# A change to a kernel

A Trainium2 kernel in Tile for eight cores. Each change is traced through the code before it is run; then its result is given, and at the end why.

## The inputs

From the reference program:

~~~python
D_MODEL = 1024
BATCH = 1
SEQ = 256
DEPTH = 2
HEAD_DIM = 64
ROPE_THETA = 10000.0
NORM_EPS = 1e-6
N_BRANCH = 4
BRANCH_W = 4 * HEAD_DIM
A_HEADS = 4
A_BLOCK = 256
A_TOPK = 3
B_HEADS = 4
B_CMP_LEN = 32
B_CMP_STRIDE = 16
B_CMP_HIDDEN = 256
B_SLC_LEN = 64
B_SLC_TOPN = 16
B_WINDOW = 512
C_HEADS = 4
D_HEADS = 4
D_PATTERNS = ((128, 1), (512, 4), (2048, 16))
GATHER_QBLOCK = 32
DENSE_QBLOCK = 128
IN_SIZES = (
    BRANCH_W, BRANCH_W, BRANCH_W, BRANCH_W,
    BRANCH_W, 6 * HEAD_DIM, BRANCH_W, 3 * B_HEADS,
    3 * BRANCH_W, BRANCH_W,
    3 * len(D_PATTERNS) * D_HEADS * HEAD_DIM, BRANCH_W,
    N_BRANCH * D_MODEL,
)
IN_WIDTH = sum(IN_SIZES)
kernel_name = 'hybrid_moba_nsa_stickbreak_dilated'
_drawn_inputs = setup_float32
def setup_float32(seed: int = 0) -> dict:
    key = jax.random.key(0)
    ks = jax.random.split(key, 9)
    f32 = jnp.float32
    x = jax.random.normal(ks[0], (BATCH, SEQ, D_MODEL), f32)
    norm_w = 1.0 + 0.02 * jax.random.normal(ks[1], (DEPTH, D_MODEL), f32)
    w_in = jax.random.normal(ks[2], (DEPTH, D_MODEL, IN_WIDTH), f32) * D_MODEL ** -0.5
    nsa_cmp_pos = 0.02 * jax.random.normal(ks[3], (DEPTH, 2, B_CMP_LEN, HEAD_DIM), f32)
    nsa_cmp_w1 = jax.random.normal(ks[4], (DEPTH, 2, B_CMP_LEN * HEAD_DIM, B_CMP_HIDDEN), f32) * (B_CMP_LEN * HEAD_DIM) ** -0.5
    nsa_cmp_w2 = jax.random.normal(ks[5], (DEPTH, 2, B_CMP_HIDDEN, HEAD_DIM), f32) * B_CMP_HIDDEN ** -0.5
    w_up = jax.random.normal(ks[6], (DEPTH, N_BRANCH, BRANCH_W, D_MODEL), f32) * BRANCH_W ** -0.5
    w_out = jax.random.normal(ks[7], (DEPTH, D_MODEL, D_MODEL), f32) * D_MODEL ** -0.5
    final_norm_w = 1.0 + 0.02 * jax.random.normal(ks[8], (D_MODEL,), f32)
    return {'x': x, 'norm_w': norm_w, 'w_in': w_in, 'nsa_cmp_pos': nsa_cmp_pos,
            'nsa_cmp_w1': nsa_cmp_w1, 'nsa_cmp_w2': nsa_cmp_w2, 'w_up': w_up,
            'w_out': w_out, 'final_norm_w': final_norm_w}
def setup_float32(seed=0):
    import zlib
    import numpy as np
    out = dict(_drawn_inputs(seed))
    spreads = {}
    factors = {'norm_w': 4.807, 'nsa_cmp_pos': 8.0, 'final_norm_w': 2.994}
    for name, (base, spread) in spreads.items():
        noise = np.random.default_rng([zlib.crc32(name.encode()), seed]).standard_normal(out[name].shape)
        drawn = base * np.exp(spread * noise) if base else spread * noise
        out[name] = __import__('jax').numpy.asarray(drawn.astype(out[name].dtype))
    for name, factor in factors.items():
        out[name] = (out[name] * factor).astype(out[name].dtype)
    return out
def setup_inputs():
    return {k: jnp.asarray(v).astype(jnp.bfloat16) for k, v in setup_float32(0).items()}
~~~

## The kernel

This version passes the check below.

~~~python
import numpy as np
import ml_dtypes
import concourse.bass as bass
from concourse import mybir
AX = ("core_a", "core_b", "hbm")
BF = mybir.dt.bfloat16
F32 = mybir.dt.float32
HF = mybir.dt.float16
ALU = mybir.AluOpType
ACTF = mybir.ActivationFunctionType
X = mybir.AxisListType.X
XY = mybir.AxisListType.XY
NEG = -1e30
EPS = 1e-6
def input_shard_spec():
    return {
        "w_up": (None, None, None, AX),
        "w_out": (None, None, AX),
        "final_norm_w": (AX,),
    }
def _bf_consts():
    q = np.arange(128)[:, None]
    k = np.arange(128)[None, :]
    ident = np.eye(128, dtype=np.float32)
    rot = np.zeros((128, 128), np.float32)
    for h in range(2):
        for d in range(32):
            rot[h * 64 + d + 32, h * 64 + d] = -1.0
            rot[h * 64 + d, h * 64 + d + 32] = 1.0
    neg = lambda ok: np.where(ok, 0.0, NEG).astype(np.float32)
    causal = k <= q
    masks = [
        neg(causal),
        neg(k >= q),
        neg(causal & ((q - k) % 4 == 0)),
        neg((q - k) % 4 == 0),
        neg(causal & ((q - k) % 16 == 0)),
        neg((q - k) % 16 == 0),
        neg(k < q),
    ]
    j = np.arange(128)[:, None]
    upper = (j >= k).astype(np.float32)
    ones = np.ones((128, 128), np.float32)
    kk = np.arange(128)[:, None]
    qq = np.arange(128)[None, :]
    nm = np.where(kk < qq, -1.0, 0.0).astype(np.float32)
    return np.concatenate([ident, rot, *masks, upper, ones, nm, -ones, nm], axis=1).astype(ml_dtypes.bfloat16)
def _rope_consts():
    half = 32
    inv = (np.float32(10000.0) ** (-np.arange(half, dtype=np.float32) / np.float32(half))).astype(np.float32)
    ang = np.arange(256, dtype=np.float32)[None, :] * inv[np.arange(128) % 32][:, None]
    return np.concatenate([np.cos(ang), np.sin(ang)], axis=1).astype(np.float16)
def _f32_consts():
    starts = np.arange(15) * 16
    tok = np.arange(256).reshape(2, 128).T
    vis = (starts[None, None, :] + 31) <= tok[:, :, None]
    add = np.where(vis, 0.0, NEG).astype(np.float32).reshape(128, 30)
    v01 = vis.astype(np.float32).reshape(128, 30)
    ident = np.eye(128, dtype=np.float32)
    ones = np.ones((128, 128), np.float32)
    return np.concatenate([add, v01, ident, ones, 2.0 * ident], axis=1).astype(np.float32)
def _flags():
    lo = (np.arange(128) < 64).astype(np.float32)
    hi = 1.0 - lo
    z = np.zeros(128, np.float32)
    o = np.ones(128, np.float32)
    t0 = [o, o, hi, z, z, z, lo, o]
    t1 = [hi, hi, o, o, 0.125 * lo, lo, z, z]
    return np.stack([np.stack(t0, 1), np.stack(t1, 1)], 0).reshape(256, 8).astype(np.float32)
T_GROUPS = [
    ((0, 64), 1932), ((1024, 64), 2956),
    ((256, 64), 2188), ((1408, 0), 3724),
    ((1024, 64), 3212), ((1536, 0), 3468),
    ((1280, 0), 3980), ((1344, 0), 4236),
]
N_GROUPS = [
    ((512, 64), 2444), ((1472, 0), 4492), ((1600, 0), 4748), ((1600, 0), 5004),
    ((768, 64), 2700), ((1664, 64), 5260),
]
def kernel(tc, ins, outs):
    nc = tc.nc
    out = outs[0]
    G8 = [list(range(8))]
    pid = nc.partition_id()
    typ = nc.snap(pid % 2)
    cb = nc.inline_tensor(_bf_consts(), name="cb_tab")
    cf = nc.inline_tensor(_f32_consts(), name="cf_tab")
    cg = nc.inline_tensor(_flags(), name="cg_tab")
    cr = nc.inline_tensor(_rope_consts(), name="cr_tab")
    w_in, nw, pos, w1, w2 = (ins[k] for k in ("w_in", "norm_w", "nsa_cmp_pos", "nsa_cmp_w1", "nsa_cmp_w2"))
    w_up, w_out, fnw, xin = ins["w_up"], ins["w_out"], ins["final_norm_w"], ins["x"]
    from contextlib import ExitStack
    ET = mybir.EngineType
    with ExitStack() as st:
        cp = st.enter_context(tc.sbuf_pool(name="cp", bufs=1))
        wp = st.enter_context(tc.sbuf_pool(name="wp", bufs=1))
        ap = st.enter_context(tc.sbuf_pool(name="ap", bufs=2))
        aq = st.enter_context(tc.sbuf_pool(name="aq", bufs=1))
        pa = st.enter_context(tc.psum_pool(name="pa", bufs=8))
        st.enter_context(tc.manual_schedule(engines={ET.PE, ET.DVE, ET.Activation, ET.SP}))
        def psum(shape, dt=F32):
            return pa.tile(shape, dt, name="a", tag="a")
        xn = cp.tile([128, 2, 1024], BF, name="xn")
        for t in range(2):
            nc.sync.dma_start(out=xn[:, t, :], in_=xin[0, t * 128:t * 128 + 128, :])
        warm = cp.tile([128, 8], F32, name="warm")
        nc.gpsimd.memset(warm[:], 0.0)
        nc.scalar.activation(warm[:], warm[:], ACTF.Tanh)
        onest = cp.tile([128, 128], BF, name="onest")
        nc.gpsimd.memset(onest[:], 1.0)
        ones = onest[:]
        pw = psum([128, 128])
        for _ in range(43):
            nc.tensor.matmul(pw[:], ones, ones, start=True, stop=True)
        spid = nc.sync.partition_id()
        s_t = nc.sync.snap(spid % 2)
        s_i = nc.sync.snap(spid // 2)
        s_i64 = nc.sync.snap(s_i * 64)
        s_it = nc.sync.snap(s_i64 * s_t)
        v_i8 = nc.vector.snap((nc.vector.partition_id() // 2) * 8)
        def off(g):
            (b0, s0), b1 = g
            e = s_t * (b1 - b0) + b0
            if s0 == 64:
                return e + s_i64
            return e + s_it
        FL = cp.tile([128, 8], F32, name="FL")
        nc.sync.dma_start(out=FL[:], in_=cg[bass.ds(s_t * 128, 128), :])
        CS = cp.tile([128, 2, 256], HF, name="CS")
        nc.scalar.dma_start(out=CS[:].rearrange("p a b -> p (a b)"), in_=cr[:, :])
        CB = cp.tile([128, 256], BF, name="CB")
        nc.scalar.dma_start(out=CB[:], in_=cb[:, 0:256])
        NW = cp.tile([128, 8], BF, name="NW")
        nc.scalar.dma_start(out=NW[:], in_=nw[0, :].rearrange("(k p) -> p k", p=128))
        WT, WN, WM, W1, W2, WU, WO, PE_T = [], [], [], [], [], [], [], []
        for l in range(2):
            WT.append([wp.tile([128, 8, 128], BF, name=f"WT{l}{n}") for n in range(4)])
            WN.append(wp.tile([128, 8, 400], BF, name=f"WN{l}"))
            W1.append(wp.tile([128, 8, 256], BF, name=f"W1{l}"))
            PE_T.append(wp.tile([128, 8], BF, name=f"PE{l}"))
            W2.append(wp.tile([128, 2, 2, 64], BF, name=f"W2{l}"))
            WM.append([wp.tile([128, 8, 128], BF, name=f"WM{l}{b}") for b in range(4)])
            WU.append(wp.tile([128, 4, 2, 128], BF, name=f"WU{l}"))
            WO.append(wp.tile([128, 8, 128], BF, name=f"WO{l}"))
        def gate_on(tile_el, src_el):
            if src_el is not None:
                nc.gpsimd.tensor_copy(tile_el, src_el)
        def load_T(l, n, after=None):
            gate_on(WT[l][n][0:1, 0, 0:128:64], after)
            for h in range(2):
                nc.sync.dma_start(out=WT[l][n][:, :, h * 64:h * 64 + 64],
                                  in_=w_in[l, :, bass.ds(off(T_GROUPS[2 * n + h]), 64)].rearrange("(k p) c -> p k c", p=128))
        def load_W1(l, after=None):
            for kv in range(2):
                gate_on(W1[l][kv * 64:kv * 64 + 1, 0, 0:2], None if after is None else after[kv * 64:kv * 64 + 1, 0, 0:2])
            for kv in range(2):
                nc.sync.dma_start(out=PE_T[l][kv * 64:kv * 64 + 64, :], in_=pos[l, kv, bass.ds(s_i * 8, 8), :].rearrange("s d -> d s"))
            for kv in range(2):
                nc.sync.dma_start(out=W1[l][kv * 64:kv * 64 + 64, :, :], in_=w1[l, kv, bass.ds(s_i * 512, 512), :].rearrange("(s d) h -> d s h", d=64))
        def load_N(l, gs, after=None):
            t = WN[l]
            gate_on(t[0:1, 0, gs[0] * 64:gs[0] * 64 + 2], after)
            for n in gs:
                nc.sync.dma_start(out=t[:, :, n * 64:n * 64 + 64], in_=w_in[l, :, bass.ds(off(N_GROUPS[n]), 64)].rearrange("(k p) c -> p k c", p=128))
            if 4 in gs:
                nc.sync.dma_start(out=t[:, :, 384:393], in_=w_in[l, :, bass.ds(s_i + 1920, 9)].rearrange("(k p) c -> p k c", p=128))
        def load_W2(l, after=None):
            gate_on(W2[l][0:1, 0, 0, 0:2], after)
            for kv in range(2):
                nc.sync.dma_start(out=W2[l][:, kv, :, :], in_=w2[l, kv, :, :].rearrange("(h p) d -> p h d", p=128))
        def load_M(l, after=None):
            gate_on(WM[l][0][0:1, 0, 0:2], after)
            for b in range(4):
                nc.sync.dma_start(out=WM[l][b][:], in_=w_in[l, :, bass.ds(spid * 128 + (5516 + b * 1024), 128)].rearrange("(k p) c -> p k c", p=128))
        def load_U(l):
            for b in range(4):
                h0 = (b % 2) * 64
                nc.sync.dma_start(out=WU[l][h0:h0 + 64, :, b // 2, :], in_=w_up[l, b, :, :].rearrange("(i p) c -> p i c", p=64))
        def load_O(l, after=None):
            gate_on(WO[l][0:1, 0, 0:2], after)
            nc.sync.dma_start(out=WO[l][:], in_=w_out[l, :, :].rearrange("(k p) c -> p k c", p=128))
        load_T(0, 3)
        load_W1(0)
        load_T(0, 0)
        load_T(0, 1)
        CM = cp.tile([128, 8 * 128], BF, name="CM")
        nc.sync.dma_start(out=CM[:], in_=cb[:, 256:10 * 128])
        load_T(0, 2)
        load_N(0, (4, 5, 0, 1, 2, 3))
        load_W2(0)
        CF = cp.tile([128, 60 + 384], F32, name="CF")
        nc.sync.dma_start(out=CF[:], in_=cf[:, :])
        xsl = cp.tile([128, 2, 128], BF, name="xsl")
        nc.sync.dma_start(out=xsl[:], in_=xin[0, :, bass.ds(spid * 128, 128)].rearrange("(t p) d -> p t d", p=128))
        load_M(0)
        load_U(0)
        NW1 = cp.tile([128, 1], BF, name="NW1")
        nc.sync.dma_start(out=NW1[:], in_=nw[1, bass.ds(spid * 128, 128)].unsqueeze(1))
        FNW = cp.tile([128, 128], BF, name="FNW")
        nc.sync.dma_start(out=FNW[:], in_=fnw[:].partition_broadcast(128))
        nw1h = cp.tile([128, 1], F32, name="nw1h")
        nc.gpsimd.tensor_scalar(nw1h[:], NW1[:], 0.5, None, ALU.mult)
        ident = CB[:, 0:128]
        rot = CB[:, 128:256]
        mk = lambda n: CM[:, n * 128:n * 128 + 128]
        upper = mk(7)
        nmt = cp.tile([128, 384], BF, name="nmt")
        nc.gpsimd.memset(nmt[:, 128:256], -1.0)
        for c in (0, 2):
            nc.gpsimd.tensor_scalar(nmt[:, c * 128:c * 128 + 128], upper, -1.0, None, ALU.add)
        nmask = nmt[:]
        addm = CF[:, 0:30]
        vis01 = CF[:, 30:60]
        identf = CF[:, 60:188]
        onesf = CF[:, 188:316]
        ident2 = CF[:, 316:444]
        QZ = []
        for n in range(4):
            z = cp.tile([128, 256], HF, name=f"QZ{n}")
            nc.gpsimd.memset(z[:], 0.0)
            QZ.append(z)
        Vn = []
        T3 = []
        for l in range(2):
            v = cp.tile([128, 2, 4, 65], HF, name=f"Vn{l}")
            nc.gpsimd.memset(v[:], 1.0)
            Vn.append(v)
            v = cp.tile([128, 272], HF, name=f"T3{l}")
            nc.gpsimd.memset(v[:], 0.0)
            T3.append(v)
        vcx = cp.tile([15, 65], HF, name="vcx")
        nc.gpsimd.memset(vcx[:], 1.0)
        eps4 = cp.tile([128, 1], F32, name="eps4")
        nc.gpsimd.memset(eps4[:], 4.0 * EPS)
        mhalf = cp.tile([128, 2], F32, name="mhalf")
        nc.gpsimd.memset(mhalf[:], -0.5)
        def rms_rstd(ss, n, sc, eps):
            v = cp.tile([128, 2], F32, name=f"var{n}")
            if eps is None:
                nc.vector.tensor_scalar(v[:], ss[:], sc, EPS, ALU.mult, ALU.add)
            else:
                nc.vector.tensor_add(v[:], ss[:], eps[:])
            r = cp.tile([128, 2], F32, name=f"rstd{n}")
            nc.gpsimd.tensor_tensor(r[:], v[:], mhalf[:], ALU.pow)
            h = cp.tile([128, 2], F32, name=f"rstdh{n}")
            nc.gpsimd.tensor_scalar(h[:], r[:], 0.5, None, ALU.mult)
            return r, h
        def bcast_diag(r, n, dt=F32):
            dgs = []
            for t in range(2):
                dg = cp.tile([128, 128], dt, name=f"dgb{n}{t}")
                nc.vector.tensor_scalar(dg[:], ident if dt == HF else identf, r[:, t:t + 1], None, ALU.mult)
                dgs.append(dg)
            return dgs
        def bcast_mm(dgs, n):
            b = cp.tile([128, 256], F32, name=f"rb{n}")
            p = psum([128, 256])
            for t in range(2):
                nc.tensor.matmul(p[:, t * 128:t * 128 + 128], ones if dgs[t].dtype == HF else onesf, dgs[t][:], start=(t == 0), stop=(t == 1))
            nc.scalar.copy(b[:], p[:])
            return b
        ident16 = cp.tile([128, 128], HF, name="ident16")
        nc.gpsimd.tensor_copy(ident16[:], ident)
        ident16 = ident16[:]
        XT = cp.tile([128, 8, 260], HF, name="XT0")
        ss0 = cp.tile([128, 2], F32, name="ss0")
        for t in range(2):
            junk = aq.tile([128, 1024], BF, name="junk")
            nc.scalar.activation(junk[:], xn[:, t, :], ACTF.Square, accum_out=ss0[:, t:t + 1])
        r0, r0h = rms_rstd(ss0, 0, 1.0 / 1024.0, None)
        r0q = cp.tile([128, 2], F32, name="r0q")
        nc.gpsimd.tensor_mul(r0q[:], r0[:], r0[:])
        eps1 = cp.tile([128, 2], F32, name="eps1")
        nc.gpsimd.tensor_scalar(eps1[:], r0q[:], EPS, None, ALU.mult)
        NWf = cp.tile([128, 8], F32, name="NWf")
        nc.vector.tensor_copy(NWf[:], NW[:])
        xh = cp.tile([128, 2, 1024], HF, name="xh")
        for t in range(2):
            nc.vector.tensor_scalar(xh[:, t, :], xn[:, t, :], r0[:, t:t + 1], None, ALU.mult)
        CT = cp.tile([128, 4, 2, 256], HF, name="CT")
        def build_ct(n):
            nc.vector.tensor_scalar(CT[:, n, 0, :], CS[:, 0, :], FL[:, n:n + 1], FL[:, 4 + n:5 + n], ALU.mult, ALU.add)
            nc.vector.tensor_scalar(CT[:, n, 1, :], CS[:, 1, :], FL[:, n:n + 1], None, ALU.mult)
        for k in range(8):
            pt = psum([128, 256], HF)
            for t in range(2):
                nc.tensor.transpose(pt[:, t * 128:t * 128 + 128], xh[:, t, k * 128:k * 128 + 128], ident16)
            if k % 2 == 0:
                nc.vector.tensor_scalar(XT[:, k, 0:256], pt[:], NWf[:, k:k + 1], None, ALU.mult)
            else:
                nc.scalar.activation(XT[:, k, 0:256], pt[:], ACTF.Copy, scale=NWf[:, k:k + 1])
        for n in (3, 0, 1, 2):
            build_ct(n)
        xres = cp.tile([128, 256], F32, name="xres0")
        def filler(n, rhs=None):
            p = psum([128, 512])
            r = CM[:, 0:512] if rhs is None else rhs
            for _ in range(n):
                nc.tensor.matmul(p[:, 0:r.shape[-1]], ident, r, start=True, stop=True)
        def allgather(dst, src, stream=None):
            with tc.collective(replica_groups=G8, shared_outs=[dst[:]], sems=1, stream=stream) as cc:
                (recv,) = cc.sems
                inc = cc.remote_dma_broadcast_einops(dst[:], src[:], remote_sem=recv, repeat="R p f -> S p R f")
                cc.wait_inc(recv, inc, acquire=[dst[:]])
        for l in range(2):
            if l == 0:
                rsc, rsch, rb = [1.0, 1.0], [0.5, 0.5], None
            else:
                rstd, rstdh = rms_rstd(ss, 1, None, eps1)
                rsc, rsch = [rstd[:, t:t + 1] for t in range(2)], [rstdh[:, t:t + 1] for t in range(2)]
            pT, CSs = {}, {}
            def proj_T(n):
                pT[n] = psum([128, 256])
                for k in range(8):
                    nc.tensor.matmul(pT[n][:], WT[l][n][:, k, :], XT[:, k, 0:256], start=(k == 0), stop=(k == 7))
                cs = ap.tile([128, 2, 256], HF, name="cs")
                nc.vector.tensor_mul(cs[:], pT[n][:].unsqueeze(1).to_broadcast([128, 2, 256]), CT[:, n, :, :])
                CSs[n] = cs
            def evac(dst, src, cols):
                if l == 0:
                    nc.scalar.copy(dst, src)
                else:
                    nc.vector.tensor_mul(dst, src, cols)
            TT = [None] * 4
            def rope(n):
                cs = CSs[n]
                pr = psum([128, 256])
                nc.tensor.matmul(pr[:], ident, cs[:, 0, :], start=True, stop=False)
                nc.tensor.matmul(pr[:], rot, cs[:, 1, :], start=False, stop=True)
                if n % 2 == 0:
                    evac(QZ[n][0:64, :], pr[0:64, :], rb and rb[0:64, :])
                    evac(QZ[n + 1][64:128, :], pr[64:128, :], rb and rb[64:128, :])
                else:
                    tt = T3[l] if n == 3 else ap.tile([128, 256], HF, name="TT1")
                    evac(tt[:, 0:256], pr[:], rb and rb[:])
                    TT[n] = tt
            gr = ap.tile([128, 2, 137], F32, name="gr")
            V = Vn[l]
            def proj_NG(t):
                pg = psum([128, 137])
                for k in range(8):
                    nc.tensor.matmul(pg[:], XT[:, k, t * 128:t * 128 + 128], WN[l][:, k, 256:393], start=(k == 0), stop=(k == 7))
                return pg
            def proj_NV(t, ks=(0, 8), pv=None):
                if pv is None:
                    pv = psum([128, 256])
                for k in range(*ks):
                    nc.tensor.matmul(pv[:], XT[:, k, t * 128:t * 128 + 128], WN[l][:, k, 0:256], start=(k == 0), stop=(k == 7))
                return pv
            ge = ap.tile([128, 2, 137], F32, name="ge")
            sil = ap.tile([128, 2, 128], F32, name="sil")
            gs = ap.tile([128, 2, 9], F32, name="gs")
            def v_ev(t, pn):
                nc.scalar.activation(V[:, t, :, 0:64], pn[:].rearrange("p (u d) -> p u d", u=4), ACTF.Copy, scale=rsc[t])
            def e_ev(t, pn):
                nc.scalar.activation(ge[:, t, :], pn[:], ACTF.Tanh, scale=rsch[t])
            def g_ev(t, pn):
                nc.vector.tensor_scalar(gr[:, t, :], pn[:], rsch[t], None, ALU.mult)
            def gate(t, s=True):
                if s:
                    nc.vector.tensor_scalar(gs[:, t, :], ge[:, t, 128:137], 1.0, 0.5, ALU.add, ALU.mult)
                nc.vector.scalar_tensor_tensor(sil[:, t, :], ge[:, t, 0:128], 1.0, gr[:, t, 0:128], ALU.add, ALU.mult)
            if l == 1:
                dgb = bcast_diag(rstd, 1, HF)
            proj_T(3)
            proj_T(0)
            if l == 1:
                rb = bcast_mm(dgb, 1)
            rope(3)
            blk = aq.tile([128, 8, 15], HF, name="blk")
            nc.vector.tensor_tensor(
                blk[:], T3[l][:, bass.ds(v_i8, 240)].rearrange("p (n s) -> p s n", s=16)[:, 0:8, :],
                PE_T[l][:].unsqueeze(2).to_broadcast([128, 8, 15]), ALU.add)
            proj_T(1)
            hp = aq.tile([128, 60], HF, name="hp")
            for kv in range(2):
                a0 = kv * 64
                ph = psum([128, 2, 15])
                for h in range(2):
                    for s in range(8):
                        nc.tensor.matmul(ph[:, h, :], W1[l][a0:a0 + 64, s, h * 128:h * 128 + 128], blk[a0:a0 + 64, s, :], start=(s == 0), stop=(s == 7))
                nc.scalar.copy(hp[:, kv * 30:kv * 30 + 30], ph[:].rearrange("p b c -> p (b c)"))
            HG = aq.tile([128, 8, 60], HF, name="HG")
            allgather(HG, hp, "mlp")
            rope(0)
            rope(1)
            proj_T(2)
            if l == 0:
                filler(2)
            if l == 1:
                load_N(1, (0, 1, 2, 3), hp[0:1, 0:2])
                load_M(1)
                load_U(1)
            pay = ap.tile([128, 256], HF, name="pay")
            sig = aq.tile([128, 4, 256], F32, name="sig")
            def merge_mm(b, ks=(0, 8), pm=None):
                if pm is None:
                    pm = psum([128, 256])
                for k in range(*ks):
                    nc.tensor.matmul(pm[:], WM[l][b][:, k, :], XT[:, k, 0:256], start=(k == 0), stop=(k == 7))
                return pm
            def merge_ev(b, pm):
                if l == 0:
                    mm = pm
                else:
                    mm = ap.tile([128, 256], F32, name="mm")
                    nc.vector.tensor_mul(mm[:], pm[:], rb[:])
                nc.scalar.activation(sig[:, b, :], mm[:], ACTF.Tanh, scale=0.5)
            def merge(bs):
                for b in bs:
                    merge_ev(b, merge_mm(b))
            def sm_score(q, k, mask):
                dm, om = mask
                s = psum([128, 384])
                nc.tensor.matmul(s[:, 0:128], q[:, 0:128], k[:, 0:128], start=True, stop=False)
                nc.tensor.matmul(s[:, 0:128], ident, dm, start=False, stop=True)
                nc.tensor.matmul(s[:, 128:384], q[:, 128:256], k[:, 0:256], start=True, stop=False)
                if om is not None:
                    nc.tensor.matmul(s[:, 128:256], ident, om, start=False, stop=False)
                nc.tensor.matmul(s[:, 256:384], ident, dm, start=False, stop=True)
                return s
            def diag(m, name, eng):
                d = ap.tile([128, 128], BF, name=name)
                eng.tensor_scalar(d[:], ident, m, -1.0, ALU.mult, ALU.mult)
                return d
            def sm_st(units, masks, u):
                q, k = units[u]
                dm, om = masks[u]
                p = psum([128, 384])
                nc.tensor.matmul(p[:, 0:256], k[:, 0:128], q[:, 0:256], start=True, stop=False)
                nc.tensor.matmul(p[:, 256:384], k[:, 128:256], q[:, 128:256], start=False, stop=False)
                nc.tensor.matmul(p[:, 0:128], dm, ident, start=False, stop=False)
                if om is not None:
                    nc.tensor.matmul(p[:, 128:256], om, ident, start=False, stop=False)
                nc.tensor.matmul(p[:, 256:384], dm, ident, start=False, stop=False)
                return p
            def sm_dg(p, dgs, du):
                nc.tensor.matmul(p[:, 0:128], ones, dgs[0, du][:], start=False, stop=False)
                nc.tensor.matmul(p[:, 128:256], ones, dgs[1, du][:], start=False, stop=False)
                nc.tensor.matmul(p[:, 256:384], ones, dgs[1, du][:], start=False, stop=True)
            def sm_exp(p, u):
                e = ap.tile([128, 384], HF, name=f"pt{u}")
                nc.scalar.activation(e[:], p[:], ACTF.Exp, scale=0.125)
                return e
            def finish(N, qbs=(0, 1)):
                pt = psum([128, len(qbs) * 128], HF)
                for qb in qbs:
                    nc.tensor.transpose(pt[:, (qb - qbs[0]) * 128:(qb - qbs[0]) * 128 + 128], N[:, qb, :], ident16)
                nc.scalar.copy(pay[:, qbs[0] * 128:qbs[0] * 128 + len(qbs) * 128], pt[:])
            with tc.If(typ < 1) as cmp:
                units = [(QZ[0], TT[1]), (QZ[1], TT[1]), (QZ[1], QZ[3])]
                masks = [(mk(0), None)] * 3
                m = ap.tile([128, 3, 2], F32, name="mx")
                dgs = {}
                def umax(u, qb):
                    nc.vector.tensor_reduce(m[:, u, qb:qb + 1], ss_[u][:, qb * 128:128 + qb * 256], X, ALU.max)
                def udg(u, qb, eng):
                    dgs[qb, u] = diag(m[:, u, qb:qb + 1], f"dg{qb}{u}", eng)
                ss_ = [sm_score(*units[u], masks[u]) for u in range(2)]
                for qb in range(2):
                    umax(0, qb)
                for qb in range(2):
                    udg(0, qb, nc.gpsimd)
                rope(2)
                ps = [sm_st(units, masks, u) for u in range(2)]
                pg = [None, None]
                ss_.append(sm_score(*units[2], masks[2]))
                ps.append(sm_st(units, masks, 2))
                if l == 0:
                    filler(3)
                for qb in range(2):
                    umax(1, qb)
                for qb in range(2):
                    udg(1, qb, nc.gpsimd)
                hx = ap.tile([128, 60], F32, name="hx")
                h2 = ap.tile([128, 60], F32, name="h2")
                hg = ap.tile([128, 2, 2, 15], HF, name="hg")
                umax(2, 0)
                nc.vector.tensor_reduce(hx[:], HG[:, 0::2, :].rearrange("p r c -> p c r"), X, ALU.add)
                nc.vector.tensor_mul(h2[:], hx[:], hx[:])
                umax(2, 1)
                nc.vector.tensor_scalar(h2[:], h2[:], 0.044715, 1.0, ALU.mult, ALU.add)
                udg(2, 0, nc.vector)
                nc.vector.tensor_mul(h2[:], h2[:], hx[:])
                udg(2, 1, nc.vector)
                pts = [None] * 3
                pk = psum([128, 128])
                kc = ap.tile([64, 15], HF, name="kc")
                def cmp_kv():
                    for h in range(2):
                        nc.tensor.matmul(pk[0:64, 0:15], W2[l][:, 0, h, :], hg[:, 0, h, :], start=(h == 0), stop=(h == 1))
                    for h in range(2):
                        nc.tensor.matmul(pk[0:15, 64:128], hg[:, 1, h, :], W2[l][:, 1, h, :], start=(h == 0), stop=(h == 1))
                    nc.vector.tensor_scalar(kc[:], pk[0:64, 0:15], 0.5, None, ALU.mult)
                    nc.vector.tensor_scalar(vcx[:, 0:64], pk[0:15, 64:128], 0.5, None, ALU.mult)
                if l == 1:
                    pg[0] = proj_NG(0)
                    e_ev(0, pg[0])
                for u in range(2):
                    sm_dg(ps[u], dgs, u)
                    pts[u] = sm_exp(ps[u], u)
                nc.scalar.activation(h2[:], h2[:], ACTF.Tanh, scale=0.7978845608028654)
                nc.vector.scalar_tensor_tensor(hg[:].rearrange("p a b c -> p (a b c)"), h2[:], 1.0, hx[:], ALU.add, ALU.mult)
                if l == 0:
                    pg[0] = proj_NG(0)
                    e_ev(0, pg[0])
                else:
                    pg[1] = proj_NG(1)
                sm_dg(ps[2], dgs, 2)
                pts[2] = sm_exp(ps[2], 2)
                if l == 0:
                    pg[1] = proj_NG(1)
                e_ev(1, pg[1])
                pv = proj_NV(0, (0, 4))
                cmp_kv()
                for t in range(2):
                    g_ev(t, pg[t])
                    gate(t)
                proj_NV(0, (4, 8), pv)
                v_ev(0, pv)
                psc = psum([128, 2, 15])
                for qb in range(2):
                    nc.tensor.matmul(psc[:, qb, :], QZ[2][0:64, qb * 128:qb * 128 + 128], kc[:], start=True, stop=True)
                sc = ap.tile([128, 2, 15], F32, name="sc")
                nc.vector.tensor_tensor(sc[:].rearrange("p a b -> p (a b)"), psc[:].rearrange("p a b -> p (a b)"), addm, ALU.add)
                mc = ap.tile([128, 2], F32, name="mc")
                nc.vector.tensor_reduce(mc[:], sc[:], X, ALU.max)
                nc.vector.tensor_tensor(sc[:], sc[:], mc[:].unsqueeze(2).to_broadcast([128, 2, 15]), ALU.subtract)
                nc.scalar.activation(sc[:], sc[:], ACTF.Exp, scale=0.125)
                pct = ap.tile([15, 256], HF, name="pct")
                pcb = ap.tile([128, 2, 15], HF, name="pcb")
                w = ap.tile([128, 2, 3], F32, name="wr")
                wc = ap.tile([128, 2], F32, name="wc")
                tm = ap.tile([128, 2, 3, 64], F32, name="tm")
                os_ = ap.tile([128, 2, 64], F32, name="os")
                N = ap.tile([128, 2, 128], HF, name="N")
                pos_ = [None, None]
                def po_mm(qb):
                    po = pos_[qb] = psum([128, 195])
                    for u in range(3):
                        o = po[:, u * 65:u * 65 + 65]
                        nc.tensor.matmul(o, pts[u][:, qb * 128:qb * 128 + 128], V[:, 0, u, :], start=True, stop=(qb == 0))
                        if qb == 1:
                            nc.tensor.matmul(o, pts[u][:, 256:384], V[:, 1, u, :], start=False, stop=True)
                def po_w(qb):
                    po = pos_[qb]
                    nc.vector.reciprocal(w[:, qb, :], po[:, 64::65])
                    nc.vector.tensor_mul(w[:, qb, 1:3], w[:, qb, 1:3], gs[:, qb, 4:9:4])
                def po_ev(qb):
                    po = pos_[qb]
                    nc.vector.tensor_mul(tm[:, qb, :, :], po[:].rearrange("p (u d) -> p u d", u=3)[:, :, 0:64], w[:, qb, :].unsqueeze(2).to_broadcast([128, 3, 64]))
                    nc.gpsimd.tensor_mul(N[:, qb, 0:64], tm[:, qb, 0, :], sil[:, qb, 0:64])
                pv = proj_NV(1, (0, 4))
                po_mm(0)
                proj_NV(1, (4, 8), pv)
                v_ev(1, pv)
                po_w(0)
                nc.vector.tensor_mul(pcb[:].rearrange("p a b -> p (a b)"), sc[:].rearrange("p a b -> p (a b)"), vis01)
                po_ev(0)
                pm0 = merge_mm(0, (0, 4))
                ppt = psum([128, 256], HF)
                for qb in range(2):
                    nc.tensor.transpose(ppt[0:15, qb * 128:qb * 128 + 128], pcb[:, qb, :], ident16)
                nc.vector.tensor_copy(pct[:], ppt[0:15, :])
                nc.vector.tensor_add(os_[:, 0, :], tm[:, 0, 1, :], tm[:, 0, 2, :])
                po_mm(1)
                po_w(1)
                merge_mm(0, (4, 6), pm0)
                poc = psum([128, 2, 65])
                for qb in range(2):
                    nc.tensor.matmul(poc[:, qb, :], pct[:, qb * 128:qb * 128 + 128], vcx[:], start=True, stop=True)
                merge_mm(0, (6, 8), pm0)
                po_ev(1)
                nc.vector.tensor_scalar(wc[:], poc[:, :, 64], 1e-30, None, ALU.max)
                nc.vector.tensor_add(os_[:, 1, :], tm[:, 1, 1, :], tm[:, 1, 2, :])
                nc.vector.reciprocal(wc[:], wc[:])
                nc.vector.tensor_mul(wc[:], wc[:], gs[:, :, 0])
                for qb in range(2):
                    nc.vector.scalar_tensor_tensor(os_[:, qb, :], poc[:, qb, 0:64], wc[:, qb:qb + 1], os_[:, qb, :], ALU.mult, ALU.add)
                nc.vector.tensor_mul(N[:, :, 64:128], os_[:], sil[:, :, 64:128])
                pm1 = merge_mm(1)
                if l == 1:
                    pm2 = merge_mm(2, (0, 4))
                finish(N)
                merge_ev(0, pm0)
                merge_ev(1, pm1)
                if l == 1:
                    merge_mm(2, (4, 8), pm2)
                else:
                    pm2 = merge_mm(2)
                merge_ev(2, pm2)
                merge([3])
            with cmp.Else():
                pz = psum([128, 384])
                q, k = QZ[0], TT[1]
                nc.tensor.matmul(pz[:, 0:256], k[:, 0:128], q[:, 0:256], start=True, stop=False)
                nc.tensor.matmul(pz[:, 256:384], k[:, 128:256], q[:, 128:256], start=False, stop=True)
                units = [(QZ[1], TT[1]), (QZ[2], TT[3]), (QZ[3], TT[3])]
                masks = [(mk(0), mk(1)), (mk(2), mk(3)), (mk(4), mk(5))]
                m = ap.tile([128, 2, 3], F32, name="mj")
                def jmax(u):
                    for qb in range(2):
                        nc.vector.tensor_reduce(m[:, qb, u:u + 1], ss_[u][:, qb * 128:128 + qb * 256], X, ALU.max)
                ss_ = [sm_score(*units[0], masks[0])]
                jmax(0)
                rope(2)
                sp = aq.tile([128, 384], F32, name="sp")
                nc.scalar.activation(sp[:], pz[:], ACTF.Softplus)
                nc.scalar.activation(warm[:], warm[:], ACTF.Tanh)
                ps = [sm_st(units, masks, 0)]
                if l == 1:
                    pg = proj_NG(0)
                    e_ev(0, pg)
                for u in (1, 2):
                    ss_.append(sm_score(*units[u], masks[u]))
                Lf = aq.tile([128, 384], F32, name="Lf")
                Lh = aq.tile([128, 384], HF, name="Lh")
                Ll = aq.tile([128, 384], HF, name="Ll")
                jmax(1)
                jmax(2)
                mm2 = ap.tile([128, 2], F32, name="mj2")
                nc.vector.tensor_reduce(mm2[:], m[:], X, ALU.max)
                dgs = {(qb, 0): diag(mm2[:, qb:qb + 1], f"dg{qb}0", nc.vector) for qb in range(2)}
                nc.vector.tensor_mul(Lf[:], sp[:], nmask)
                nc.scalar.copy(Lh[:], Lf[:])
                nc.vector.tensor_sub(Ll[:], Lf[:], Lh[:])
                for u in (1, 2):
                    ps.append(sm_st(units, masks, u))
                if l == 0:
                    filler(4)
                if l == 0:
                    pg = proj_NG(0)
                    e_ev(0, pg)
                g_ev(0, pg)
                pv = proj_NV(0)
                v_ev(0, pv)
                gate(0, False)
                pts = []
                for u in range(3):
                    sm_dg(ps[u], dgs, 0)
                    pts.append(sm_exp(ps[u], u))
                nc.tensor.matmul(pz[:, 0:128], mk(6), ident, start=False, stop=False, skip_group_check=True)
                nc.tensor.matmul(pz[:, 256:384], mk(6), ident, start=False, stop=False, skip_group_check=True)
                for n, L in enumerate((Lh, Ll)):
                    nc.tensor.matmul(pz[:, 0:384], upper, L[:], start=False, stop=False, skip_group_check=True)
                    nc.tensor.matmul(pz[:, 128:256], ones, L[:, 256:384], start=False, stop=(n == 1), skip_group_check=True)
                pc = aq.tile([128, 384], HF, name="pc")
                nc.scalar.activation(pc[:], pz[:], ACTF.Exp)
                pg = proj_NG(1)
                e_ev(1, pg)
                g_ev(1, pg)
                pv = proj_NV(1)
                v_ev(1, pv)
                gate(1, False)
                pm0 = merge_mm(0)
                po = psum([128, 2, 130])
                for qb in range(2):
                    nc.tensor.matmul(po[:, qb, 0:64], pc[:, qb * 128:qb * 128 + 128], V[:, 0, 0, 0:64], start=True, stop=(qb == 0))
                    if qb == 1:
                        nc.tensor.matmul(po[:, qb, 0:64], pc[:, 256:384], V[:, 1, 0, 0:64], start=False, stop=True)
                    o = po[:, qb, 65:130]
                    for u in range(3):
                        nc.tensor.matmul(o, pts[u][:, qb * 128:qb * 128 + 128], V[:, 0, u + 1, :], start=(u == 0), stop=(qb == 0 and u == 2))
                        if qb == 1:
                            nc.tensor.matmul(o, pts[u][:, 256:384], V[:, 1, u + 1, :], start=False, stop=(u == 2))
                w = ap.tile([128, 2], F32, name="wr1")
                nc.vector.reciprocal(w[:], po[:, :, 129])
                N = ap.tile([128, 2, 128], HF, name="N")
                nc.vector.tensor_mul(N[:, :, 0:64], po[:, :, 0:64], sil[:, :, 0:64])
                for qb in range(2):
                    nc.vector.scalar_tensor_tensor(N[:, qb, 64:128], po[:, qb, 65:129], w[:, qb:qb + 1], sil[:, qb, 64:128], ALU.mult, ALU.mult)
                pm1 = merge_mm(1, (0, 4))
                finish(N)
                merge_mm(1, (4, 8), pm1)
                merge_ev(0, pm0)
                merge_ev(1, pm1)
                merge([2, 3])
            if l == 0:
                dgb0 = bcast_diag(r0, 0)
            WD = aq.tile([128, 8, 256], HF, name="WD")
            allgather(WD, pay)
            load_O(l, pay[0:1, 0:2])
            if l == 0:
                load_W1(1)
            gu = aq.tile([128, 4, 256], HF, name="gu")
            ga = aq.tile([128, 2, 256], HF, name="ga")
            for c in range(2):
                pus = [psum([128, 256]) for _ in range(2)]
                for i in range(4):
                    for bb in range(2):
                        nc.tensor.matmul(pus[bb][:], WU[l][bb * 64:bb * 64 + 64, i, c, :], WD[bb * 64:bb * 64 + 64, 2 * i + c, :], start=(i == 0), stop=(i == 3))
                for bb in range(2):
                    nc.vector.scalar_tensor_tensor(gu[:, 2 * c + bb, :], sig[:, 2 * c + bb, :], 1.0, pus[bb][:], ALU.add, ALU.mult)
                eng = nc.gpsimd if c == 0 else nc.vector
                eng.tensor_add(ga[:, c, :], gu[:, 2 * c, :], gu[:, 2 * c + 1, :])
            yb = ap.tile([128, 256], HF, name="yb")
            nc.vector.tensor_add(yb[:], ga[:, 0, :], ga[:, 1, :])
            if l == 0:
                pt = psum([128, 256], BF)
                for t in range(2):
                    nc.tensor.transpose(pt[:, t * 128:t * 128 + 128], xsl[:, t, :], ident)
                nc.scalar.copy(xres[:], pt[:])
                r0b = bcast_mm(dgb0, 0)
                rnw = cp.tile([128, 256], F32, name="rnw")
                nc.gpsimd.tensor_scalar(rnw[:], r0b[:], nw1h[:, 0:1], None, ALU.mult)
                filler(3)
            if l == 1:
                filler(3)
            filler(14 if l == 0 else 8, yb[:])
            if l == 0:
                px = psum([128, 256])
                nc.tensor.matmul(px[:], ident2, xres[:], start=True, stop=False)
            else:
                pfs = []
                for t in range(2):
                    pf = psum([128, 128])
                    nc.tensor.matmul(pf[:], xres[:, t * 128:t * 128 + 128], ident2, start=True, stop=False)
                    pfs.append(pf)
            Y = aq.tile([128, 8, 256], HF, name="Y")
            allgather(Y, yb)
            if l == 0:
                load_T(1, 3, yb[0:1, 0:2])
                load_T(1, 0)
                for k in range(8):
                    nc.tensor.matmul(px[:], WO[l][:, k, :], Y[:, k, :], start=False, stop=(k == 7))
                sq = aq.tile([128, 256], BF, name="sq")
                nc.scalar.activation(sq[:], px[:], ACTF.Square, scale=1.0 / 64.0)
                pay3u = aq.tile([128, 260], mybir.dt.uint16, name="pay3")
                pay3 = pay3u[:].bitcast(HF)
                nc.vector.tensor_mul(pay3[:, 0:256], px[:], rnw[:])
                filler(2)
                pss = psum([128, 2])
                for t in range(2):
                    nc.tensor.matmul(pss[:, t:t + 1], sq[:, t * 128:t * 128 + 128], ones[:, 0:1], start=True, stop=True)
                nc.vector.tensor_mul(pay3u[:, 256:260].bitcast(F32), pss[:], r0q[:])
                nx = cp.tile([128, 256], F32, name="xres1")
                nc.vector.tensor_scalar(nx[:], px[:], 0.5, None, ALU.mult)
                xres = nx
                XTu = cp.tile([128, 8, 260], mybir.dt.uint16, name="XT1")
                allgather(XTu, pay3u)
                XT = XTu[:].bitcast(HF)
                load_T(1, 1, pay3[0:1, 0:2])
                load_T(1, 2)
                load_N(1, (4, 5))
                load_W2(1)
                filler(15, pay3[:, 0:256])
                ss = cp.tile([128, 2], F32, name="ss1")
                nc.vector.tensor_reduce(ss[:], XTu[:, :, 256:260].bitcast(F32).rearrange("p r t -> p t r"), X, ALU.add)
            else:
                pay4u = aq.tile([128, 260], mybir.dt.uint16, name="pay4")
                pay4 = pay4u[:].bitcast(BF)
                junk = aq.tile([128, 1024], BF, name="junk")
                ssf = pay4u[:, 256:260].bitcast(F32)
                for t in range(2):
                    pf = pfs[t]
                    for k in range(8):
                        nc.tensor.matmul(pf[:], Y[:, k, t * 128:t * 128 + 128], WO[l][:, k, :], start=False, stop=(k == 7))
                    nc.scalar.activation(junk[:, 0:128], pf[:], ACTF.Square, accum_out=ssf[:, t:t + 1])
                    nc.vector.tensor_mul(pay4[:, t * 128:t * 128 + 128], pf[:], FNW[:])
                nc.scalar.activation(warm[:], warm[:], ACTF.Sqrt)
                FOu = cp.tile([128, 8, 260], mybir.dt.uint16, name="FO")
                allgather(FOu, pay4u)
                FO = FOu[:].bitcast(BF)
                s2 = cp.tile([128, 2], F32, name="s2")
                nc.vector.tensor_reduce(s2[:], FOu[:, :, 256:260].bitcast(F32).rearrange("p r t -> p t r"), X, ALU.add)
                v2 = cp.tile([128, 2], F32, name="v2")
                nc.scalar.activation(v2[:], s2[:], ACTF.Sqrt, bias=eps4[:], scale=1.0 / 1024.0)
                r2 = cp.tile([128, 2], F32, name="r2")
                nc.vector.reciprocal(r2[:], v2[:])
                ob = cp.tile([128, 2, 8, 128], BF, name="ob")
                nc.vector.tensor_scalar(ob[:, 0, 0:4, :], FO[:, 0:4, 0:128], r2[:, 0:1], None, ALU.mult)
                nc.sync.dma_start(out=out[0, 0:128, 0:512], in_=ob[:, 0, 0:4, :].rearrange("p r d -> p (r d)"))
                nc.scalar.activation(ob[:, 0, 4:8, :], FO[:, 4:8, 0:128], ACTF.Copy, scale=r2[:, 0:1])
                nc.vector.tensor_scalar(ob[:, 1, :, :], FO[:, :, 128:256], r2[:, 1:2], None, ALU.mult)
                nc.scalar.dma_start(out=out[0, 0:128, 512:1024], in_=ob[:, 0, 4:8, :].rearrange("p r d -> p (r d)"))
                nc.sync.dma_start(out=out[0, 128:256, :], in_=ob[:, 1, :, :].rearrange("p r d -> p (r d)"))
~~~

## The check

Each version is built for the chip and then run in the instruction-level simulator with its race detector on. The run must end, and the outputs must be finite and agree with the reference within bounds. A version can fail by a data race, a semaphore race, a deadlock, NaN or inf, wrong values, a read of memory that it has not written, or a refusal by the build. The simulator fills memory that was never written with NaN and refuses most reads of bytes that still belong to an earlier tile. Tile gives a tile its slot at its first write; tiles of one tag take their slots in the order in which the code first writes them, while other ready work may be reordered; a deadlock over slots is found when the kernel is built.

## Change 1, to the kernel above

~~~diff
--- before.py
+++ after.py
@@ -27,24 +27,9 @@
         for d in range(32):
             rot[h * 64 + d + 32, h * 64 + d] = -1.0
             rot[h * 64 + d, h * 64 + d + 32] = 1.0
-    neg = lambda ok: np.where(ok, 0.0, NEG).astype(np.float32)
-    causal = k <= q
-    masks = [
-        neg(causal),
-        neg(k >= q),
-        neg(causal & ((q - k) % 4 == 0)),
-        neg((q - k) % 4 == 0),
-        neg(causal & ((q - k) % 16 == 0)),
-        neg((q - k) % 16 == 0),
-        neg(k < q),
-    ]
-    j = np.arange(128)[:, None]
-    upper = (j >= k).astype(np.float32)
-    ones = np.ones((128, 128), np.float32)
-    kk = np.arange(128)[:, None]
-    qq = np.arange(128)[None, :]
-    nm = np.where(kk < qq, -1.0, 0.0).astype(np.float32)
-    return np.concatenate([ident, rot, *masks, upper, ones, nm, -ones, nm], axis=1).astype(ml_dtypes.bfloat16)
+    upper = (k <= q).astype(np.float32)
+    every = [np.where((q - k[:, 0:d]) % d == 0, 0.0, NEG).astype(np.float32) for d in (4, 16)]
+    return np.concatenate([ident, rot, upper, *every], axis=1).astype(ml_dtypes.bfloat16)
 def _rope_consts():
     half = 32
     inv = (np.float32(10000.0) ** (-np.arange(half, dtype=np.float32) / np.float32(half))).astype(np.float32)
@@ -128,8 +113,8 @@
         nc.sync.dma_start(out=FL[:], in_=cg[bass.ds(s_t * 128, 128), :])
         CS = cp.tile([128, 2, 256], HF, name="CS")
         nc.scalar.dma_start(out=CS[:].rearrange("p a b -> p (a b)"), in_=cr[:, :])
-        CB = cp.tile([128, 256], BF, name="CB")
-        nc.scalar.dma_start(out=CB[:], in_=cb[:, 0:256])
+        CB = cp.tile([128, 404], BF, name="CB")
+        nc.scalar.dma_start(out=CB[:], in_=cb[:, :])
         NW = cp.tile([128, 8], BF, name="NW")
         nc.scalar.dma_start(out=NW[:], in_=nw[0, :].rearrange("(k p) -> p k", p=128))
         WT, WN, WM, W1, W2, WU, WO, PE_T = [], [], [], [], [], [], [], []
@@ -183,8 +168,7 @@
         load_W1(0)
         load_T(0, 0)
         load_T(0, 1)
-        CM = cp.tile([128, 8 * 128], BF, name="CM")
-        nc.sync.dma_start(out=CM[:], in_=cb[:, 256:10 * 128])
+        CM = cp.tile([128, 7 * 128], BF, name="CM")
         load_T(0, 2)
         load_N(0, (4, 5, 0, 1, 2, 3))
         load_W2(0)
@@ -203,7 +187,7 @@
         ident = CB[:, 0:128]
         rot = CB[:, 128:256]
         mk = lambda n: CM[:, n * 128:n * 128 + 128]
-        upper = mk(7)
+        upper = CB[:, 256:384]
         nmt = cp.tile([128, 384], BF, name="nmt")
         nc.gpsimd.memset(nmt[:, 128:256], -1.0)
         for c in (0, 2):
@@ -272,6 +256,15 @@
         nc.gpsimd.tensor_mul(r0q[:], r0[:], r0[:])
         eps1 = cp.tile([128, 2], F32, name="eps1")
         nc.gpsimd.tensor_scalar(eps1[:], r0q[:], EPS, None, ALU.mult)
+        below = cp.tile([128, 128], BF, name="below")
+        nc.gpsimd.tensor_scalar(mk(0), upper, -1.0, -NEG, ALU.add, ALU.mult)
+        nc.gpsimd.tensor_tensor(below[:], upper, ident, ALU.subtract)
+        nc.gpsimd.tensor_scalar(mk(1), below[:], NEG, None, ALU.mult)
+        nc.gpsimd.tensor_copy(mk(3).rearrange("p (a b) -> p a b", b=4), CB[:, 384:388].unsqueeze(1).to_broadcast([128, 32, 4]))
+        nc.gpsimd.tensor_copy(mk(5).rearrange("p (a b) -> p a b", b=16), CB[:, 388:404].unsqueeze(1).to_broadcast([128, 8, 16]))
+        nc.gpsimd.tensor_tensor(mk(2), mk(0), mk(3), ALU.min)
+        nc.gpsimd.tensor_tensor(mk(4), mk(0), mk(5), ALU.min)
+        nc.gpsimd.tensor_scalar(mk(6), below[:], -1.0, -NEG, ALU.add, ALU.mult)
         NWf = cp.tile([128, 8], F32, name="NWf")
         nc.vector.tensor_copy(NWf[:], NW[:])
         xh = cp.tile([128, 2, 1024], HF, name="xh")
~~~

### Trace

1. The hunks, in diff order:
 - `_bf_consts` now returns `[ident, rot, upper, *every]`. The widths are 128+128+128+4+16 = 404 bf16 columns.
 - `CB` grows from 256 to 404 columns and loads `cb[:, :]`.
 - `CM` shrinks from 1024 to 896 columns, and its sync DMA goes.
 - `upper` moves from `mk(7)` to `CB[:, 256:384]`.
 - A new tile `below` (pool `cp`) and eight GpSimd instructions fill `mk(0)` to `mk(6)`.
 - No PSUM tag, collective or explicit semaphore is touched.

2. Host table. `q` is (128,1) and `k` is (1,128), both defined in the unchanged head of the function. The old `upper = (j >= k)` has `j` equal to `q`, so the new `(k <= q)` is the same matrix. `q - k[:, 0:d]` broadcasts to (128,d). For d=4 the block is 128×4, and for d=16 it is 128×16. The loop variables `h` and `d` do not overwrite `q` or `k`, and `NEG` is global. The offsets are ident 0–127, rot 128–255, upper 256–383, d4 384–387 and d16 388–403. They match `CB[:, 256:384]`, `CB[:, 384:388]` and `CB[:, 388:404]`. Indices close.

3. The `CB` load. The destination is [128,404] bf16 and the source is the whole inline table, 128×404, so the shapes agree at 808 bytes a row. `ident` and `rot` keep their columns. The DMA precedes in code every reader of `CB`, among them `nmt`, `ident16`, the new instructions and the matmuls. Tile therefore puts a completion wait on each.

4. Is any column of `CM` read but never written, now that the DMA is gone? Writers, in order: `mk(0)`, `mk(1)`, `mk(3)`, `mk(5)`, `mk(2)`, `mk(4)`, `mk(6)`. Seven blocks of 128 make columns 0–895, the whole tile. Outside the new block, the readers are `filler`'s `CM[:, 0:512]` (blocks 0–3), `mk(0)` in the If branch, and `mk(0)` through `mk(6)` in the Else branch. A search for `mk(7)` or a column from 896 up finds only the old `upper = mk(7)`, which is changed. Nothing unwritten is read.

5. Does a reader come before a writer in code order? The writers stand after `eps1`, before the layer loop. The first `CM` reader outside the new block is `filler(2)` at `l == 0`, after `proj_T(2)`. The warm-up matmuls use `ones`, and the `XT` transposes use `ident16`. `nmt` is built before the new block, but from `upper` and hence from `CB`, not `CM`. All reads come later, so each has a recorded RAW dependency on a GpSimd write.

6. Values, per mask, element (q,k):
 - `mk(0)`: (upper−1)·1e30. k≤q gives 0·1e30 = 0; k>q gives −1e30. The old value was `neg(causal)`: equal.
 - `below` = upper − ident: 1 for k<q, 0 on the diagonal (1−1), 0 above it (0−0).
 - `mk(1)` = below·(−1e30): −1e30 for k<q, otherwise −0.0. The old `neg(k >= q)` is the same up to the sign of zero, which adds nothing in a matmul.
 - `mk(6)` = (below−1)·1e30: 0 for k<q, −1e30 for k≥q. The old `neg(k < q)`: equal.
 The products stay below the fp32 and bf16 maxima and involve no infinity, so 0·1e30 does not give NaN. The bf16 rounding of −1e30 is the one the host table used.

7. Periodic masks. In `mk(3).rearrange("p (a b) -> p a b", b=4)`, column 4a+b receives d4 column b. Sample (q=5, k=9): a=2, b=1 and (5−1)%4 = 0, so 0; directly (5−9)%4 = 0, allowed. Sample (q=127, k=126): b=2 and 125%4 = 1, so NEG; directly 1%4 = 1, NEG. For `mk(5)`, a runs 0–7 and b 0–15, and 8·16 = 128. Sample (q=17, k=33): b=1 and 16%16 = 0, allowed; directly −16%16 = 0. The Python modulus is non-negative on both sides, so periodicity holds for k>q too.

8. Combined masks. `mk(2) = min(mk(0), mk(3))` and `mk(4) = min(mk(0), mk(5))`: each is 0 only when both conditions hold and −1e30 otherwise, which is the old AND. Both inputs are written before in code: `mk(0)` first, then `mk(3)` and `mk(5)`. Is the order safe on GpSimd, which `manual_schedule` does not list and which Tile may reorder? The RAW dependencies on `CM` and `below` bind it.

9. GpSimd hazards. The Trainium skill's GPSIMD page warns that consecutive Pool instructions do not order the eight cores across partitions. Every new instruction reads and writes all 128 partitions elementwise, so core k touches only partitions 16k to 16k+15. Nothing crosses cores, and Tile adds semaphores where it tracks a dependency.

10. Operand legality. All the new operands are SBUF bf16, with no PSUM operand for GpSimd. Element starts in bytes are 0, 512, 768 and 776 for the `CB` slices, and multiples of 256 in `CM`: all are multiples of 2, which meets the alignment rule on the SBUF page. The broadcast sources [128,32,4] and [128,8,16] have a step-0 middle dimension on the read side only, and their shapes equal the destinations'. Partitions come from dim 0. `tensor_scalar` with two immediates, `tensor_copy` and `tensor_tensor` on GpSimd follow forms used in the file; `ALU.min` is the only new opcode, an elementwise two-input compare. None accumulates.

11. Can waiting for GpSimd form a cycle? The new instructions depend on the `CB` DMA alone, besides each other. That DMA sits on the ACT queue behind the `warm` Tanh, which needs the `warm` memset on GpSimd. The memset has no dependency on `CB`, and it precedes in code. None of the new writes waits on PE or DVE, since `CM` has no earlier reader and `below` is a fresh single-use tile. No cycle.

12. Reads in the branches. Outside the new block, `mk(4)`, `mk(5)` and `mk(6)` are read in the Else only. Could the wait be lost there? `nmt` is likewise written by GpSimd outside and read by DVE in `nc.vector.tensor_mul(Lf[:], sp[:], nmask)` in the Else; Tile emits waits per instruction from its access history, and the If is scheduled as a unit after its inputs. The second layer only reads `CM` again, and no writer follows, so no WAR arises.

13. Remaining places. `matmul(pz, upper, L)` takes `upper` from `CB`, still bf16 with the same values. `filler` writes a PSUM tile that nobody reads. Space: `CB` +296 bytes, `CM` −256, `below` +256: under 1 KiB, small. Removing the sync DMA takes its completion wait with it; the consumers now wait on GpSimd instead.

14. Weighing. No fault was found. The riskiest new access is `filler`'s and the Else branch's read of `CM`, now without a DMA. It is closed by the seven `mk(n)` writes after `eps1`, which cover all 896 columns before the loop with equal values. The remaining doubt is the builder's acceptance of `ALU.min` with bf16 on GpSimd. The forecast is a pass.

Verdict before the run: it passes the check (chance of passing: 92 in 100).

### Result

The version was refused by the build.

~~~text
AssertionError: tensor_tensor on nc.gpsimd: min with in0 dt.bfloat16, in1 dt.bfloat16 and out dt.bfloat16 has no Pool-engine datapath: with a floating-point out the Pool engine runs only pow, or add, subtract and mult on floating-point inputs (neuron-cc: NCC_IBIR766 "the Pool engine only supports pow/add/subtract/mult for float TensorTensor", or NCC_IXCG966 / NCC_IXCG083 when in0 is a 32- or 64-bit integer); use nc.vector.tensor_tensor
~~~

## Trying a fix

The message refuses `tensor_tensor` on `nc.gpsimd` with `min` and bf16 in both inputs and the output: for a floating-point output the Pool engine runs only pow, or add, subtract and mult. The first such line is `nc.gpsimd.tensor_tensor(mk(2), mk(0), mk(3), ALU.min)`; the line for `mk(4)` makes the same slip. Step 14 doubted this but did not decide it. A repair can combine the two masks with a supported operation, or move to `nc.vector`. `ALU.add` keeps the masks on GpSimd, as the change set out to do: 0+0 is 0, one forbidden condition gives -1e30, and two give -2e30, finite in bf16 and just as forbidding. The vector engine would do too, but would place two GpSimd-dependent instructions in its manually ordered stream.

~~~diff
--- before.py
+++ after.py
@@ -263,6 +263,6 @@
         nc.gpsimd.tensor_copy(mk(3).rearrange("p (a b) -> p a b", b=4), CB[:, 384:388].unsqueeze(1).to_broadcast([128, 32, 4]))
         nc.gpsimd.tensor_copy(mk(5).rearrange("p (a b) -> p a b", b=16), CB[:, 388:404].unsqueeze(1).to_broadcast([128, 8, 16]))
-        nc.gpsimd.tensor_tensor(mk(2), mk(0), mk(3), ALU.min)
-        nc.gpsimd.tensor_tensor(mk(4), mk(0), mk(5), ALU.min)
+        nc.gpsimd.tensor_tensor(mk(2), mk(0), mk(3), ALU.add)
+        nc.gpsimd.tensor_tensor(mk(4), mk(0), mk(5), ALU.add)
         nc.gpsimd.tensor_scalar(mk(6), below[:], -1.0, -NEG, ALU.add, ALU.mult)
         NWf = cp.tile([128, 8], F32, name="NWf")
~~~

Both lines now use an operation that the message lists for floating-point inputs. Masked scores become about -1e30 or -2e30; the diagonal stays allowed in every row, so each maximum is finite and `Exp` gives 0 for either value. No tile, byte or dependency is added. The open risk is a second refusal or a fault that this one hid, such as a wait on the GpSimd writes, but `mk(6)` repeats the form of `mk(0)`, which was accepted. Chance of passing: 91 in 100.

The patched version passed the check.

The patched version passed the check, so the build accepts `ALU.add` on both lines and the outputs agree within bounds; it was not run on a chip. The run tested the two edits together, not singly. The patch cures the fault and keeps the masks on GpSimd, adding no order. It gives up exact equality with the old masks, since doubly forbidden positions hold -2e30. The printed code shows no further place to mend.

## Why change 1 failed

The message supplies the deciding rule: the opcode set of a Pool `tensor_tensor` depends on the dtypes, and `min` is outside the set for a floating-point output. Before the change no such instruction existed for these masks. The host combined the conditions in numpy with `&`, and a DMA brought the finished table into `CM`.

On a chip. The build refuses this version, so no program exists and nothing reaches a chip.

The trace in hindsight. Step 10 went wrong. It said "`ALU.min` is the only new opcode, an elementwise two-input compare" and closed legality on operand shape, memory and alignment, assuming without support that Pool runs any elementwise operation. Step 14 named the exact doubt, "the builder's acceptance of `ALU.min` with bf16 on GpSimd", and still forecast a pass.

The printed code gave a warning but no rule: the float two-input Pool operations in the passing kernel are `ALU.pow`, `tensor_mul` and `tensor_add`, and none is a min or max.

`ALU.min` was not the only opcode new to that engine. The passing kernel uses `ALU.subtract` only on `nc.vector`, and none of its `nc.gpsimd.tensor_scalar` calls takes two immediates, so step 10 was also wrong that these follow forms used in the file. Both forms were legal all the same: the message lists `subtract`, and the patched version keeps both and passed.

The values in steps 6 and 7 hold, including the remark that `mk(1)` differs only in the sign of zero.

To carry over. When a change moves mask building or other float two-input work to `nc.gpsimd.tensor_tensor`, check the ALU opcode against the Pool list (`pow`, `add`, `subtract`, `mult`) as well as the dtypes and shapes. Until that list settles it, an opcode that the kernel uses nowhere else on that engine should stay an open question.
